# A change to a kernel

A Trainium2 kernel in raw Bass. Each change is traced through the code before it is run; then its result is given, and at the end why.

## The inputs

From the reference program:

~~~python
D_MODEL = 2048
BATCH = 1
SEQ = 512
DEPTH = 1
CHUNK = 64
EPS = 1e-6
SSM_WIDTH = D_MODEL // 4
SSM_GROUP = 16
SSM_GROUPS = SSM_WIDTH // SSM_GROUP
SSM_STATE = 64
MLSTM_WIDTH = D_MODEL - SSM_WIDTH
MLSTM_HEADS = 4
MLSTM_HEAD_DIM = MLSTM_WIDTH // MLSTM_HEADS
CONV_WIDTH = 4
PEER_HEADS = 8
PEER_QUERY_DIM = 256
PEER_NKEYS = 128
PEER_TOPK = 16
PEER_EXPERTS = PEER_NKEYS * PEER_NKEYS
PEER_TOKEN_BLOCK = 128
IN_SPLITS = (SSM_WIDTH, MLSTM_WIDTH, MLSTM_WIDTH, MLSTM_HEADS, MLSTM_HEADS, D_MODEL, D_MODEL)
IN_WIDTH = sum(IN_SPLITS)
IN_OFFSETS = tuple(int(o) for o in np.cumsum(IN_SPLITS)[:-1])
kernel_name = 'hybrid_s5_mlstm_peer_block'
~~~

The reference program's inputs, by name, type and shape:

~~~text
x: float32 [1, 512, 2048]
norm1_g: float32 [1, 2048]
w_in: float32 [1, 2048, 7688]
lam_re: float32 [1, 32, 64]
lam_im: float32 [1, 32, 64]
log_dt: float32 [1, 32]
b_re: float32 [1, 32, 64, 16]
b_im: float32 [1, 32, 64, 16]
c_re: float32 [1, 32, 16, 64]
c_im: float32 [1, 32, 16, 64]
d_skip: float32 [1, 512]
w_glu: float32 [1, 512, 4096]
conv_w: float32 [1, 4, 1536]
conv_b: float32 [1, 1536]
w_q: float32 [1, 4, 384, 384]
w_k: float32 [1, 4, 384, 384]
w_v: float32 [1, 4, 384, 384]
b_i: float32 [1, 4]
b_f: float32 [1, 4]
mh_gain: float32 [1, 1536]
mlstm_skip: float32 [1, 1536]
w_mlstm_out: float32 [1, 1536, 2048]
w_out: float32 [1, 2048, 2048]
norm2_g: float32 [1, 2048]
w_query: float32 [1, 2048, 2048]
key1: float32 [1, 8, 128, 128]
key2: float32 [1, 8, 128, 128]
expert_u: float32 [1, 16384, 2048]
expert_v: float32 [1, 16384, 2048]
norm_f_g: float32 [2048]
~~~

## The kernel

This version passes the check below. Parts that the changes do not touch are left out, as marked.

~~~python
from contextlib import ExitStack
import numpy as np
import concourse.bass as bass
from concourse import mybir
ALU = mybir.AluOpType
ACT = mybir.ActivationFunctionType
AX_X = mybir.AxisListType.X
F32 = mybir.dt.float32
F32R = mybir.dt.float32r
I32 = mybir.dt.int32
U32 = mybir.dt.uint32
P = 128
T = 512
D = 2048
KC = D // P
SSM_W, ML_W, HEADS, HD = 512, 1536, 4, 384
# ... lines 17 to 19 left out
PH, NKEY, TOPK = 8, 128, 16
# ... lines 21 to 24 left out
U_HEAD = 108
# ... lines 26 to 41 left out
O_GLU, O_QKV, O_YB, O_WO, O_UP = 60, 92, 132, 148, 164
V_G1, V_G2, V_GF, V_DSKIP, V_CW, V_CB, V_GAIN, V_SKIP = 0, 16, 32, 48, 52, 100, 112, 124
V_LRE, V_LIM, V_LDT, V_BI, V_BF, N_VEC = 136, 152, 168, 184, 185, 186
# ... lines 45 to 49 left out
def build(nc, a, out_d):
    ctx = ExitStack()
    with ctx:
        base = (nc.sbuf_base + 63) // 64 * 64
        room = nc.sbuf_usable_end - base
        def S(name, shape, dt, kb):
            size = 4 * int(np.prod(shape[1:]))
            assert kb * 1024 + size <= room, (name, kb * 1024 + size, room)
            return nc.alloc_sbuf_tensor_at(name, shape, dt, offset=base + int(kb * 1024))
        def sem(name):
            return ctx.enter_context(nc.semaphore(name))
# ... lines 61 to 63 left out
        vec = S("vec", [P, N_VEC], F32, 202)
# ... lines 65 to 69 left out
        rs = S("rs", [P, T], F32, 205.25)
# ... lines 71 to 73 left out
        xt = S("xt", [P, 2, T], F32, 184)
# ... lines 75 to 134 left out
        h2 = S("h2", [P, KC, T], F32, 48)
        t_hi = S("t_hi", [P, KC, T], F32R, 96)
        t_lo = S("t_lo", [P, KC, T], F32R, 128)
        key_hi = S("key_hi", [P, PH, 2, NKEY], F32R, 160)
        key_lo = S("key_lo", [P, PH, 2, NKEY], F32R, 168)
# ... lines 140 to 145 stand in the diff
        i12 = S("i12", [P, 2, TB, TOPK], F32, 198)
        cand = S("cand", [P, TB, TOPK, TOPK], F32, 88)
        eq = S("eq", [P, TB * TOPK, TOPK], F32, 92)
        tv = S("tv", [P, TB, TOPK], F32, 198.5)
        pos = S("pos", [P, TB, TOPK], U32, 198.75)
# ... lines 151 to 154 left out
        slot = S("slot", [P, 3, TB, PH, TOPK], F32, 176)
# ... lines 156 to 178 left out
        mm = [bank("mm0"), bank("mm1")]
        sb_ = [bank("sc0"), bank("sc1")]
        dn, st = bank("dn"), bank("st")
        pv = [bank("pv0"), bank("pv1")]
        heads_out = [pv[0], pv[1], st]
        qkv_bank = [mm[0], mm[1], sb_[0], sb_[1], mm[0], mm[1], mm[0], mm[1], mm[0], mm[1]]
        bank_parts = [b[:].rearrange("p (t a j) -> p t a j", t=2, a=2) for b in (pv[0], pv[1], sb_[0], sb_[1])]
        vo = [pv[0], pv[1], sb_[0], sb_[1]]
        vo2 = [vo, [mm[0], mm[1], dn, st]]
# ... lines 188 to 197 left out
        hi_done, lo_done = sem("hi_done"), sem("lo_done")
        proj_done, proj_free = sem("proj_done"), sem("proj_free")
# ... lines 200 to 203 left out
        xn_done, ahi_done = sem("xn_done"), sem("ahi_done")
        alo_done = [sem("alo_done0"), sem("alo_done1")]
# ... lines 206 to 225 left out
        key_in, khi_done, klo_done = sem("key_in"), sem("khi_done"), sem("klo_done")
        qp_done, qhi_done, qlo_done = sem("qp_done"), sem("qhi_done"), sem("qlo_done")
# ... lines 228 to 233 left out
        gst_out = [sem("gst_out0"), sem("gst_out1")]
        up_out, up_in = [sem("up_out0"), sem("up_out1")], [sem("up_in0"), sem("up_in1")]
        h2_out, h2_in, g_in = sem("h2_out"), sem("h2_in"), sem("g_in")
        gated_done, acthi_done, actlo_done = sem("gated_done"), sem("acthi_done"), sem("actlo_done")
        v_done, v_free, half_done = sem("v_done"), sem("v_free"), sem("half_done")
# ... lines 239 to 244 stand in the diff
        dve_step, pool_step = sem("dve_step"), sem("pool_step")
        s5_step, ml_step, pk_step = sem("s5_step"), sem("ml_step"), sem("pk_step")
        waited = sem("waited")
        ms_done, msd_done = sem("ms_done"), sem("msd_done")
        block = ctx.enter_context(nc.Block())
        @block.sync
        def _(sp):
# ... lines 252 to 255 left out
            with sp.Fori(1, U_DOWN // 2) as m:
                for k in range(2):
                    sp.wait_ge(hi_done, 2 * m + k - 1)
                    sp.wait_ge(lo_done, 2 * m + k - 1)
                    sp.dma_start(raw[:, k, :], a["stream"][2 * m + k]).then_inc(raw_in[k], 16)
            gg_src = g_d.rearrange("n i (g j) t -> g i n (j t)", j=8)
            def load_down(g, v):
                sp.wait_ge(hi_done, U_DOWN + 8 * g + v - 1)
                sp.wait_ge(lo_done, U_DOWN + 8 * g + v - 1)
                sp.dma_start(raw[:, v % 2, :], a["stream"][U_DOWN + 8 * g + 4 * (v % 2) + v // 2])\
                    .then_inc(raw_in[v % 2], 16)
            for g in range(GROUPS_D - 1):
                for v in range(8):
                    load_down(g, v)
                    if v == 0:
                        sp.wait_ge(proj_done, O_UP + N_UP)
# ... lines 272 to 284 left out
        def _(pool):
# ... lines 286 to 290 left out
            pool.dma_start(vec[:], a["vecs"]).then_inc(vec_in, 16)
# ... lines 292 to 303 left out
            with pool.Fori(0, KC // 2) as p:
                pool.wait_ge(ahi_done, 2 * p + 2)
                pool.tensor_tensor(hn_lo[:, 2 * p + 1, :], x[:, 2 * p + 1, :], hn_hi[:, 2 * p + 1, :].bitcast(F32),
                                   ALU.subtract).then_inc(alo_done[1], 1)
# ... lines 308 to 310 left out
            pool.wait_ge(proj_free, SC)
            with pool.Fori(0, SC) as c:
# ... lines 313 to 320 left out
                pool.tensor_copy(rc[:, 4:5], vec[:, V_DSKIP:V_DSKIP + SC].rearrange("p (c k) -> p c k", k=1)[:, c, :])\
                    .then_inc(chunk_done, 1)
                for k in range(4):
# ... lines 324 to 329 left out
                    pool.tensor_tensor(rin[:, 1, :], ptmp[:, 0, :], ptmp[:, 1, :], ALU.subtract).then_inc(prot_done, 1)
# ... lines 331 to 347 left out
            def conv_lo(h, c):
                pool.wait_ge(xchi_done, 3 * h + c + 1)
                pool.tensor_tensor(xc_lo[:, 3 * h + c, :], xcf[:, c % 2, :],
                                   xc_hi[:, 3 * h + c, :].bitcast(F32), ALU.subtract).then_inc(xclo_done, 1)
            for c in range(HC):
                conv_lo(0, c)
            def glu_block(p, b):
                pool.wait_ge(proj_free, O_GLU + 4 * p + 2 * b + 2)
# ... lines 356 to 378 left out
            def xm_low(h):
                for c in range(HC):
                    pool.wait_ge(xmhi_done, 3 * h + c + 1)
                    pool.tensor_tensor(xm_lo[:, c, :], xmr[:, c, :], xm_hi[:, c, :].bitcast(F32), ALU.subtract)\
# ... lines 383 to 387 left out
            def head(h, first, last, before_last):
                if not first:
# ... lines 390 to 401 left out
                if not first:
# ... lines 403 to 408 left out
                if not first:
# ... lines 410 to 440 left out
            with pool.Fori(0, KC // 2 - 1) as p:
                for b in range(2):
                    add_square(0, 2 * p + b, sq, b)
                    pool.wait_ge(proj_free, O_WO + 2 * p + b + 1)
# ... lines 445 to 447 left out
            def next_lo(m, k):
                nm, nk = (m, 1) if k == 0 else (m + 1, 0)
                pool.wait_ge(hi_done, 2 * nm + nk + 1)
                pool.tensor_tensor(wlo[:, nk, :], raw[:, nk, :], whi[:, nk, :].bitcast(F32), ALU.subtract)\
                    .then_inc(lo_done, 1)
# ... lines 453 to 464 stand in the diff
                    for tb in range(TB):
                        e = eqs[r][:, tb * TOPK:(tb + 1) * TOPK, :]
                        last = pool.tensor_tensor(
                            e, e, i12[:, r, tb, :].unsqueeze(1).to_broadcast([P, TOPK, TOPK]), ALU.mult)
                    last.then_inc(eqm_done, 1)
# ... lines 470 to 476 stand in the diff
                head_lo(hd, (2, 3, 4, 5))
            next_lo(U_FILL // 2, 0)
            indices(PH - 1)
            for jj in (1, 2, 3):
                next_lo((U_FILL + jj) // 2, jj % 2)
            pool.wait_ge(hot_used, 8 + 16 * BLOCKS)
            pool.dma_start(h2[:], h2_d).then_inc(h2_in, 16)
# ... lines 484 to 494 left out
            pool.wait_ge(proj_done, O_UP + N_UP)
# ... lines 496 to 523 left out
        def _(act):
            def met():
                act.wait_ge(const_done, 4)
            def split_hi(m, k, free=None):
# ... lines 528 to 530 left out
                act.activation(whi[:, k, :], raw[:, k, :], ACT.Copy).then_inc(hi_done, 1)
            def next_hi(m, k, free):
                nm, nk = (m, 1) if k == 0 else (m + 1, 0)
                split_hi(nm, nk, free)
            def root(r):
                act.wait_ge(ms_done, r + 1)
                act.activation(rs[:], ms[:], ACT.Ln).then_inc(ln_done, 1)
                act.wait_ge(ln_done, r + 1)
                act.activation(rs[:], rs[:], ACT.Exp, scale=-0.5).then_inc(rt_done, 1)
            act.wait_ge(const_done, 4)
            act.activation(ones_r[:], ones[:], ACT.Copy).then_inc(onesr_done, 1)
# ... lines 542 to 549 left out
            with act.Fori(0, KC) as d:
                met()
                act.wait_ge(xn_done, d + 1)
                act.activation(hn_hi[:, d, :], x[:, d, :], ACT.Copy).then_inc(ahi_done, 1)
            for nu in range(SC):
                next_hi(nu // 2, nu % 2, (proj_done, nu))
                act.wait_ge(proj_done, nu + 1)
                act.activation(uT[:, nu, :], mm[nu % 2][:], ACT.Copy).then_inc(proj_free, 1)
            def spilled(m, k, func):
                next_hi(m, k, (proj_done, 2 * m + k))
                act.wait_ge(proj_done, 2 * m + k + 1)
                act.wait_ge(stage_out[k], 16 * (m - U_XM // 2))
                act.activation(stage[:, k, :], mm[k][:], func).then_inc(proj_free, 1)
                act.wait_ge(proj_free, 2 * m + k + 1)
                act.dma_start(spill[2 * m + k - U_XM], stage[:, k, :]).then_inc(stage_out[k], 16)
            with act.Fori(U_XM // 2, U_Z // 2) as m:
                for k in range(2):
                    spilled(m, k, ACT.Copy)
            act.wait_ge(ge_sem, 1)
            act.activation(gt[0:HEADS, 2, :], gt[0:HEADS, 1, :], ACT.Exp, scale=-1.0).then_inc(ge_sem, 1)
# ... lines 570 to 573 left out
            act.activation(gout[0:HEADS, 2, :], gt[0:HEADS, 0, :], ACT.Exp, scale=-1.0).then_inc(gates_done, 1)
            for k in range(2):
                spilled(U_GA // 2 - 1, k, ACT.Sigmoid)
            with act.Fori(0, SC) as c:
                for k in range(4):
                    m = U_GA // 2 + 4 * c + k
                    spilled(m, 0, ACT.Sigmoid)
                    for r in range(2):
# ... lines 582 to 585 left out
                        act.activation(bus[:, r, :], sb_[r][:], ACT.Copy).then_inc(bus_done, 1)
# ... lines 587 to 591 left out
                act.activation(y_hi[:, c, :], dtmp[:, 0, :], ACT.Copy).then_inc(yhi_done, 1)
            def conv_high(h, c):
# ... lines 594 to 599 left out
                act.activation(xc_hi[:, 3 * h + c, :], xcf[:, c % 2, :], ACT.Copy).then_inc(xchi_done, 1)
# ... lines 601 to 606 left out
            with act.Fori(0, 4) as q:
                for k in range(2):
                    for b in range(2):
                        act.wait_ge(proj_done, O_GLU + 8 * q + 4 * k + 2 * b + 2)
                        act.wait_ge(proj_free, O_GLU + 8 * q + 4 * k + 2 * b - 2)
                        act.activation(sgt[:, b, :], (mm, pv)[b][1][:], ACT.Sigmoid).then_inc(sg_done, 1)
                    split_hi(U_GLU // 2 + q + 1, k, (proj_done, O_GLU + 8 * q + 4 * k + 4))
            def xm_high(h):
                act.wait_ge(xm_in, 16 * h + 16)
                for c in range(HC):
                    act.activation(xm_hi[:, c, :], xmr[:, c, :], ACT.Copy).then_inc(xmhi_done, 1)
# ... lines 618 to 621 left out
            def tail_root(h):
                act.wait_ge(msd_done, h + 1)
                act.activation(rs[:], rd[:], ACT.Ln).then_inc(vln_done, 1)
                act.wait_ge(vln_done, h + 1)
                act.activation(rs[:], rs[:], ACT.Exp, scale=-0.5).then_inc(std_done, 1)
            def tail_high(h):
                for c in range(HC):
                    met()
                    act.wait_ge(hf_done, 3 * h + c + 1)
                    act.activation(xc_hi[:, 3 * h + c, :], hh[:, c, :], ACT.Copy).then_inc(hfhi_done, 1)
            def head(h, first, last):
                def qkv(j):
                    act.wait_ge(proj_done, O_QKV + 10 * h + j + 1)
                    src, scale = qkv_bank[j][:], HD ** -0.5 if 3 <= j < 6 else 1.0
                    dst = q_hi[:, j, :] if j < 3 else k_hi[:, j - 3, :] if j < 6 else v_hi[:, j - 6, :]
                    act.activation(dst, src if j < 6 else src[:, 0:HD], ACT.Copy, scale=scale).then_inc(qkv_hi_done, 1)
# ... lines 638 to 640 left out
                def weighted_high(s):
                    act.wait_ge(pf_done, 4 * h + s + 1)
                    act.activation(p_hi[:, s, P * s:T], pf[:, s % 2, 0:T - P * s], ACT.Copy).then_inc(phi_done, 1)
                qkv(0)
                qkv(1)
                if not last:
                    if not first:
# ... lines 648 to 653 left out
                if not first:
# ... lines 655 to 660 left out
                if not first:
# ... lines 662 to 672 left out
                split_hi(U_QKV // 2 + h + 1, 0, (proj_done, O_QKV + 10 * h + 10))
# ... lines 674 to 678 left out
                if not first:
                    tail_high(h - 1)
            act.wait_ge(proj_done, O_QKV)
# ... lines 682 to 689 left out
            def merged_high(p, k, split=True):
                if split:
                    next_hi(U_YB // 2 + p, k, (proj_done, O_YB + 2 * p + k))
                met()
                act.wait_ge(mt_done, 2 * p + k + 1)
                act.activation(mg_hi[:, 2 * p + k, :], mt[:, k, :], ACT.Copy).then_inc(mghi_done, 1)
# ... lines 696 to 701 left out
            act.wait_ge(mglo_done, KC)
            act.activation(key_hi[:], key_raw[:], ACT.Copy).then_inc(khi_done, 1)
            with act.Fori(0, KC // 2) as p:
                for k in range(2):
                    next_hi(U_WO // 2 + p, k, (proj_done, O_WO + 2 * p + k))
# ... lines 707 to 719 stand in the diff
                    .then_inc(ev_out, 16)
            def stored_up(half, k):
                n = 2 * half + k
                act.wait_ge(proj_done, O_UP + n + 1)
                act.wait_ge(up_out[k], 16 * half)
# ... lines 725 to 751 stand in the diff
                ups(hd)
            for jj in range(4):
                next_hi((U_FILL + jj) // 2, jj % 2, (proj_done, O_UP + N_FILL + jj))
                stored_up((N_FILL + jj) // 2, jj % 2)
                gather_rows(PH, jj)
                if jj == 1:
                    softmax_exp(PH - 1)
                if jj == 2:
                    for v in range(3):
                        act.wait_ge(tr_done, v + 1)
                        act.activation(gate_hi[:, 0:TD] if v == 0 else slot_t[:, v - 1, 0:TD],
                                       (dn, pv[0], pv[1])[v][:, 0:TD], ACT.Copy).then_inc(trc_done, 1)
            with act.Fori(0, BLOCKS // 2) as r2:
                for s2 in range(2):
                    block_no = 2 * r2 + s2
                    act.wait_ge(gst_out[s2], 16 * r2)
                    for s in range(4):
                        m, n = U_HOT // 2 + 2 * block_no + s // 2, 4 * block_no + s
                        next_hi(m, s % 2, (proj_done, O_UP + N_HOT + n))
                        for b in range(4):
                            act.wait_ge(hot_used, 8 + 4 * n + b + 1)
                            act.activation(gst[:, s2, :, 8 * s + 2 * b:8 * s + 2 * b + 2],
                                           bank_parts[b][:, :, 0, :].rearrange("p t j -> p j t"), ACT.Copy)\
# ... lines 775 to 779 left out
            def act_high(par, v, n):
                act.wait_ge(gated_done, n + 1)
                act.activation(actb[:, par, 0, v, :], gl[:, v % 2, :], ACT.Copy).then_inc(acthi_done, 1)
            with act.Fori(0, (U_DOWN - 8 - U_PLAIN) // 4) as r:
                for s in range(4):
                    m, k = U_PLAIN // 2 + 2 * r + s // 2, s % 2
                    next_hi(m, k, (proj_done, O_UP + N_FILL - U_FILL + 2 * m + k))
                    stored_up(m - (U_FILL - N_FILL) // 2, k)
                    gather_rows(N_PLAIN // 4 + r, s)
            for v in range(8):
                m, k = U_DOWN // 2 - 4 + v // 2, v % 2
                next_hi(m, k, (proj_done, O_UP + N_FILL - U_FILL + 2 * m + k))
# ... lines 792 to 800 left out
            act.wait_ge(proj_done, O_UP + N_UP)
            with act.Fori(0, GROUPS_D - 1) as g:
                for v in range(8):
                    down_hi(g, v)
                    met()
# ... lines 806 to 808 left out
            for v in range(8):
                if v < 7:
                    down_hi(GROUPS_D - 1, v)
                if v >= 6:
                    for d in range(8 * v - 48, 8 * v - 40):
# ... lines 814 to 816 left out
                        act.activation(sqf[:, d % 2, :], h2[:, d, :], ACT.Square).then_inc(sq_done, 1)
            root(2)
        @block.vector
        def _(dve):
# ... lines 821 to 837 left out
            def split_lo(m, k):
                dve.wait_ge(hi_done, 2 * m + k + 1)
                dve.tensor_tensor(wlo[:, k, :], raw[:, k, :], whi[:, k, :].bitcast(F32), ALU.subtract)\
                    .then_inc(lo_done, 1)
            def next_lo(m, k):
                nm, nk = (m, 1) if k == 0 else (m + 1, 0)
                split_lo(nm, nk)
# ... lines 845 to 855 left out
            def cols(v0, nv):
                return vec[:, v0:v0 + nv].rearrange("p (d o) -> p d o", o=1)
            dve.wait_ge(vec_in, 16)
            norm_scale(0)
            def xn(d):
                dve.scalar_tensor_tensor(x[:, d, :], x[:, d, :], cols(V_G1, KC)[:, d, :], rs[:],
                                         ALU.mult, ALU.mult).then_inc(xn_done, 1)
            def xlo(d):
                dve.wait_ge(ahi_done, d + 1)
                dve.tensor_tensor(hn_lo[:, d, :], x[:, d, :], hn_hi[:, d, :].bitcast(F32), ALU.subtract)\
                    .then_inc(alo_done[0], 1)
# ... lines 867 to 978 left out
            gi, g1, g2, gf = (gt[0:HEADS, i, :] for i in range(4))
# ... lines 980 to 1002 left out
            dve.tensor_tensor(gi, g1, g2, ALU.add).then_inc(ge_sem, 1)
            for k in range(2):
                next_lo(U_GA // 2 - 1, k)
            with dve.Fori(0, SC) as c:
                one, count = stepper(s5_step, S5_STEPS * c)
                dve.wait_ge(chunk_done, c + 1)
                for k in range(4):
# ... lines 1010 to 1015 left out
                    for lv in range(9):
# ... lines 1017 to 1020 left out
                        one(dve.scalar_tensor_tensor(tc_[:, w:2 * w], tc_[:, 0:w], pcos, dtmp[:, 0, 0:w],
                                                     ALU.mult, ALU.subtract), wait=False)
# ... lines 1023 to 1044 left out
                    dve.tensor_tensor(rout[:, 0, :], dtmp[:, 0, :], dtmp[:, 1, :], ALU.subtract).then_inc(out_r_done, 1)
# ... lines 1046 to 1068 left out
            with dve.Fori(0, 4) as q:
                for k in range(2):
                    for b in range(2):
# ... lines 1072 to 1074 left out
                        dve.tensor_tensor(vt[:, b, :], (mm, pv)[b][0][:], sgt[:, b, :], ALU.mult).then_inc(proj_free, 2)
# ... lines 1076 to 1084 left out
            def scale(one, h, last):
# ... lines 1086 to 1088 left out
            def finish(one, h):
# ... lines 1090 to 1096 left out
                for c in range(HC):
                    dve.wait_ge(hfhi_done, 3 * h + c + 1)
                    dve.tensor_tensor(xc_lo[:, 3 * h + c, :], hh[:, c, :], xc_hi[:, 3 * h + c, :].bitcast(F32),
                                      ALU.subtract).then_inc(hflo_done, 1)
            def head(one, h, first, last):
                def qkv(j):
# ... lines 1103 to 1112 left out
                    ins.then_inc(proj_free, 1)
# ... lines 1114 to 1123 left out
                def weighted_low(s):
                    dve.wait_ge(phi_done, 4 * h + s + 1)
                    dve.tensor_tensor(p_lo[:, s, P * s:T], pf[:, s % 2, 0:T - P * s],
                                      p_hi[:, s, P * s:T].bitcast(F32), ALU.subtract).then_inc(plo_done, 1)
# ... lines 1128 to 1135 left out
                if not first:
# ... lines 1137 to 1141 left out
                if not first:
# ... lines 1143 to 1147 left out
                if not first:
                    scale(one, h - 1, last)
# ... lines 1150 to 1164 left out
                if not first:
# ... lines 1166 to 1188 left out
            scale(one, HEADS - 1, True)
            finish(one, HEADS - 1)
            def merge(p, k, split=True):
                if split:
                    next_lo(U_YB // 2 + p, k)
                dve.wait_ge(yl_in[k], 32 * p + 32)
                dve.wait_ge(proj_done, O_YB + 2 * p + k + 1)
                dve.tensor_tensor(mt[:, k, :], mm[k][:], sbl[:, k, :], ALU.mult).then_inc(proj_free, 1)
                dve.wait_ge(proj_free, O_YB + 2 * p + k + 1)
                dve.tensor_tensor(mt[:, k, :], mt[:, k, :], yal[:, k, :], ALU.add).then_inc(mt_done, 1)
                dve.wait_ge(mghi_done, 2 * p + k + 1)
                dve.tensor_tensor(mg_lo[:, 2 * p + k, :], mt[:, k, :], mg_hi[:, 2 * p + k, :].bitcast(F32),
                                  ALU.subtract).then_inc(mglo_done, 1)
# ... lines 1202 to 1204 left out
                for k in range(2):
                    merge(p, k)
            with dve.Fori(0, KC // 2) as p:
                for k in range(2):
                    next_lo(U_WO // 2 + p, k)
# ... lines 1210 to 1224 stand in the diff
                one(dve.max_index(io_[:, 0:8], vo_[:, 0:8], vals), wait=False)
                one(dve.match_replace(tw[:, 0:width], vo_[:, 0:8], vals, NEG_BIG), apart=True)
                one(dve.max(vo_[:, 8:16], tw[:, 0:width]), apart=True)
                one(dve.max_index(io_[:, 8:16], vo_[:, 8:16], tw[:, 0:width]), apart=True)
            def query_lo(hd):
                for k in range(2):
                    dve.wait_ge(qhi_done, 2 * hd + k + 1)
                    dve.tensor_tensor(qq_lo[:, k, :], pv[k][:], qq_hi[:, k, :].bitcast(F32), ALU.subtract)\
                        .then_inc(qlo_done, 1)
            def picks(one, hd):
# ... lines 1235 to 1245 left out
                dve.tensor_tensor(ge[:], tv[:], tv[:, :, 0:1].to_broadcast([P, TB, TOPK]), ALU.subtract)\
# ... lines 1247 to 1255 left out
            def gates(one, hd):
                dve.wait_ge(gexp_done, hd + 1)
                one(dve.tensor_reduce(gz[:, 0, :], ge[:], AX_X, ALU.add))
                one(dve.reciprocal(gz[:, 1, :], gz[:, 0, :]))
                one(dve.tensor_tensor(slot[:, 0, :, hd, :], ge[:], gz[:, 1, :].unsqueeze(2)
                                      .to_broadcast([P, TB, TOPK]), ALU.mult), wait=False)
                for r in range(2):
                    dve.wait_ge(eqm_done, 2 * hd + r + 1)
# ... lines 1264 to 1270 stand in the diff
                one, count = stepper(pk_step, PICK_STEPS + PK_STEPS * (hd - 1))
                query_lo(hd)
                gates(one, hd - 1)
                picks(one, hd)
                assert count[0] == PK_STEPS, count
            one, count = stepper(pk_step, PICK_STEPS + PK_STEPS * (PH - 1))
            gates(one, PH - 1)
            dve.wait_ge(trc_done, 3)
            dve.tensor_tensor(gate_lo[:, 0:TD], dn[:, 0:TD], gate_hi[:, 0:TD].bitcast(F32), ALU.subtract)\
                .then_inc(glo_done, 1)
            dve.wait_ge(slot_done, 2 * PH)
# ... lines 1282 to 1288 left out
            step(dve.tensor_scalar(idx_f[:, 1, :], j_g, 1.5, 0.25, ALU.subtract, ALU.mult))
# ... lines 1290 to 1319 left out
            dve.wait_ge(lo_done, U_HOT + 1)
            hot_rows(0, 0)
            with dve.Fori(0, BLOCKS // 2 - 1) as r:
                for i in range(8):
                    m = U_HOT // 2 + 4 * r + i // 2
                    next_lo(m, i % 2)
                    hot_rows(8 * r + i + 1, (i + 1) % 2)
                    gather(8 * r + i, i // 4, i % 4)
            for i in range(8):
                r = BLOCKS // 2 - 1
                next_lo(U_HOT // 2 + 4 * r + i // 2, i % 2)
# ... lines 1331 to 1337 left out
            def act_low(par, v, n):
                dve.wait_ge(acthi_done, n + 1)
                dve.tensor_tensor(actb[:, par, 1, v, :], gl[:, v % 2, :], actb[:, par, 0, v, :].bitcast(F32),
                                  ALU.subtract).then_inc(actlo_done, 1)
            def down_lo(g, v):
                split_lo((U_DOWN + v + 1) // 2 + 4 * g, (v + 1) % 2)
            def add_down(g, q):
                for b in range(4):
                    dve.wait_ge(v_done, 16 * g + 4 * q + b + 1)
                    dve.tensor_tensor(h2[:, 4 * q + b, 0:TD], h2[:, 4 * q + b, 0:TD], vo2[q % 2][b][:, 0:TD],
                                      ALU.add).then_inc(v_free, 1)
            def weigh(s, b, fill, first=False):
                dve.wait_ge(gv_in[b], 16 * fill)
                if first:
# ... lines 1352 to 1414 left out
        def _(pe):
            def mm3(out, lh, ll, rh, rl, start, stop):
                pe.matmul(out, lh, rh, start=start, stop=False)
                pe.matmul(out, lh, rl, start=False, stop=False)
                return pe.matmul(out, ll, rh, start=False, stop=stop)
            def w(k, c0, width=P):
                return whi[:, k, c0:c0 + width], wlo[:, k, c0:c0 + width]
            def proj(m, k, o, rh, rl, kc=KC, b=None, c0=0, wait=True):
                if wait:
                    pe.wait_ge(lo_done, 2 * m + k + 1)
                pe.wait_ge(proj_free, o - 1)
                out = mm[k if b is None else b][:]
                for d in range(kc):
                    last = mm3(out, *w(k, c0 + P * d), rh[:, d, :], rl[:, d, :], d == 0, d == kc - 1)
                last.then_inc(proj_done, 1)
            def sum_squares(r):
                pe.wait_ge(qsum_done, (KC + 1) * r)
                pe.matmul(st[:], ones[:], sq_sum[:], start=True, stop=True).then_inc(ssq_done, 1)
# ... lines 1433 to 1436 left out
            pe.wait_ge(lo_done, 1)
            for d in range(KC):
                pe.wait_ge(alo_done[d % 2], d // 2 + 1)
                last = mm3(mm[0][:], *w(0, P * d), hn_hi[:, d, :], hn_lo[:, d, :], d == 0, d == KC - 1)
            last.then_inc(proj_done, 1)
            pe.wait_ge(lo_done, 2)
            for d in range(KC):
                last = mm3(mm[1][:], *w(1, P * d), hn_hi[:, d, :], hn_lo[:, d, :], d == 0, d == KC - 1)
            last.then_inc(proj_done, 1)
# ... lines 1446 to 1477 left out
            pe.wait_ge(proj_free, O_GLU)
            with pe.Fori(0, 4) as q:
                for k in range(2):
                    pe.wait_ge(lo_done, U_GLU + 2 * q + k + 1)
                    for j in range(4):
                        pe.wait_ge(proj_free, O_GLU + 8 * q + 4 * k + 2 * (j // 2) - 2)
# ... lines 1484 to 1486 left out
                        last.then_inc(proj_done, 1)
# ... lines 1488 to 1498 left out
            def head(h, first):
                ma = U_QKV // 2 + h
                o = O_QKV + 10 * h
                def qk(j):
                    if j < 2:
                        pe.wait_ge(proj_free, o + j - 1)
                    elif j < 4:
                        pe.wait_ge(pf_done, 4 * h)
                    else:
                        pe.wait_ge(proj_free, o + j - 3)
                    for d in range(HC):
                        last = mm3(qkv_bank[j][:], *w(j // 3, HD * d + P * (j % 3)), xc_hi[:, 3 * h + d, :],
                                   xc_lo[:, 3 * h + d, :], d == 0, d == HC - 1)
                    last.then_inc(proj_done, 1)
                def value(s):
                    pe.wait_ge(proj_free, o + 6 + s - 1)
                    for d in range(HC):
                        vh, vl = w(0, 3 * HD, HD) if d == 0 else w(1, (2 + d) * HD, HD)
                        ts_ = slice(P * s, P * s + P)
                        last = mm3(mm[s % 2][:, 0:HD], xm_hi[:, d, ts_], xm_lo[:, d, ts_], vh, vl, d == 0, d == HC - 1)
                    last.then_inc(proj_done, 1)
                def scores(s):
                    pe.wait_ge(pf_done, 4 * h + s - 1 if s >= 2 else 4 * h)
                    ks = slice(P * s, P * s + P)
                    for d in range(HC):
                        last = mm3(sb_[s % 2][:, 0:T - P * s], k_hi[:, d, ks], k_lo[:, d, ks],
# ... lines 1525 to 1530 left out
                pe.wait_ge(lo_done, 2 * ma + 1)
# ... lines 1532 to 1534 left out
                if not first:
                    mean(h - 1)
                pe.wait_ge(lo_done, 2 * ma + 2)
                qk(3)
                qk(4)
                if not first:
                    squares(h - 1)
                qk(5)
                pe.wait_ge(proj_free, o + 6)
# ... lines 1544 to 1556 left out
                pe.wait_ge(proj_free, o + 10)
                pe.wait_ge(pv_free, 3 * h)
                pe.wait_ge(hc_done, 3 * h)
                for c in range(HC):
                    cs = slice(P * c, P * c + P)
                    for s in range(TB):
                        last = mm3(heads_out[c][:, P * s:T], v_hi[:, s, cs], v_lo[:, s, cs],
# ... lines 1564 to 1569 left out
            def merged(k, chunks):
                for d in chunks:
                    last = mm3(mm[k][:], *w(k, P * d), xc_hi[:, d, :], xc_lo[:, d, :], d == 0, d == MC - 1)
                return last
            pe.wait_ge(lo_done, U_YB + 1)
# ... lines 1575 to 1577 left out
            pe.wait_ge(lo_done, U_YB + 2)
# ... lines 1579 to 1581 left out
            for k in range(2):
                merged(k, range(MC - HC, MC)).then_inc(proj_done, 1)
            with pe.Fori(1, KC // 2) as p:
                for k in range(2):
                    proj(U_YB // 2 + p, k, O_YB + 2 * p + k, xc_hi, xc_lo, MC)
            pe.wait_ge(mglo_done, KC)
# ... lines 1588 to 1606 stand in the diff
                    for tb in range(TB):
                        ts_ = slice(P * tb, P * tb + P)
# ... lines 1609 to 1616 stand in the diff
                    pe.wait_ge(qlo_done, 2 * PH)
                    for v in range(3):
                        for tb in range(TB - 1):
                            last = pe.transpose((dn, pv[0], pv[1])[v][:, P * tb:P * tb + P],
                                                slot[:, v, tb, :, :].rearrange("p h k -> p (h k)"), ident[:])
                        last.then_inc(tr_done, 1)
                proj((U_FILL + jj) // 2, jj % 2, O_UP + N_FILL + jj, t_hi, t_lo)
            pe.sem_inc(hot_used, 8)
            with pe.Fori(0, BLOCKS) as r:
                for s in range(4):
                    m, k, n = U_HOT // 2 + 2 * r + s // 2, s % 2, 4 * r + s
                    pe.wait_ge(lo_done, 2 * m + k + 1)
                    pe.wait_ge(proj_free, O_UP + N_HOT + n - 1)
                    for d in range(KC):
                        last = mm3(mm[k][:], *w(k, P * d), t_hi[:, d, :], t_lo[:, d, :], d == 0, d == KC - 1)
# ... lines 1632 to 1640 left out
                    last.then_inc(proj_done, 1)
            with pe.Fori(U_PLAIN // 2, U_DOWN // 2) as m:
                for k in range(2):
                    proj(m, k, O_UP + N_FILL - U_FILL + 2 * m + k, t_hi, t_lo)
            def down(g, v):
                q, h, k = v // 2, v % 2, v % 2
                pe.wait_ge(lo_done, U_DOWN + 8 * g + v + 1)
                if v < 2:
                    pe.wait_ge(actlo_done, 8 * g + 4 * v + 4)
                for b in range(4):
                    if h == 0:
                        pe.wait_ge(v_free, 16 * g + 4 * q + b + 1)
                    for jj in range(4):
                        last = mm3(vo2[q % 2][b][:, 0:TD], *w(k, 512 * jj + P * b), actb[:, (g + 1) % 2, 0, 4 * h + jj, :],
                                   actb[:, (g + 1) % 2, 1, 4 * h + jj, :], h == 0 and jj == 0, h == 1 and jj == 3)
# ... lines 1656 to 1662 left out
            with pe.Fori(0, GROUPS_D - 1) as g:
                for v in range(8):
                    if v == 2:
                        pe.wait_ge(proj_free, O_UP + N_UP)
# ... lines 1667 to 1679 left out
            sum_squares(2)
# ... lines 1681 to 1683 left out
def _stream(i):
# ... lines 1685 to 1698 left out
    s[U_WO:U_HEAD] = _blocks(i["w_out"][0])
    up = i["expert_u"][0].reshape(P, P, KC, P).transpose(1, 3, 2, 0).reshape(P, P, UNIT)
    down = i["expert_v"][0].reshape(P, GROUPS_E, 4, 4, 512).transpose(1, 3, 0, 2, 4).reshape(4 * GROUPS_E, P, UNIT)
    heads = s[U_HEAD:U_FILL].reshape(PH, 6, P, UNIT)
    heads[:, 0:2] = _blocks(i["w_query"][0]).reshape(PH, 2, P, UNIT)
    heads[:, 2:6] = up[0:N_FILL].reshape(PH, 4, P, UNIT)
# ... lines 1705 to 1762 left out
~~~

## The check

Each version is built for the chip and then run in the instruction-level simulator with its race detector on. The run must end, and the outputs must be finite and agree with the reference within bounds. A version can fail by a data race, a semaphore race, a deadlock, NaN or inf, wrong values, a read of memory that it has not written, or a refusal by the build. The simulator fills memory that was never written with NaN and refuses most reads of bytes that still belong to an earlier tile.

## Change 1, to the kernel above

~~~diff
--- before.py
+++ after.py
@@ -140,6 +140,7 @@
         key_raw = S("key_raw", [P, PH, 2, NKEY], F32, 188)
         qq_hi = S("qq_hi", [P, 2, T], F32R, 80)
         qq_lo = S("qq_lo", [P, 2, T], F32R, 84)
+        tq = S("tq", [P, 2, T], F32, 176)
         tw = S("tw", [P, 256], F32, 196)
         v12 = S("v12", [P, 2, TB, TOPK], F32, 197)
         i12u = S("i12u", [P, 2, TB, TOPK], U32, 197.5)
@@ -239,6 +240,7 @@
         idx_done, el_in, ac_done, acc_done = sem("idx_done"), sem("el_in"), sem("ac_done"), sem("acc_done")
         gv_in = [sem(f"gv_in{i}") for i in range(3)]
         acct_done, acct_free = sem("acct_done"), sem("acct_free")
+        qc_done, qs_done = sem("qc_done"), sem("qs_done")
         gn_in, upn_in = sem("gn_in"), [sem("upn_in0"), sem("upn_in1")]
         ev_out = sem("ev_out")
         fin_done, fin_out = sem("fin_done"), sem("fin_out")
@@ -453,12 +455,9 @@
             pool.wait_ge(proj_free, O_UP)
             pool.dma_start(h2_d, h2[:]).then_inc(h2_out, 16)
             pool.wait_ge(khi_done, 1)
+            for b in range(2):
+                pool.wait_ge(alo_done[b], KC // 2 * (3 if b == 0 else 2))
             pool.tensor_tensor(key_lo[:], key_raw[:], key_hi[:].bitcast(F32), ALU.subtract).then_inc(klo_done, 1)
-            next_lo(U_HEAD // 2, 0)
-            with pool.Fori(0, KC // 2) as p:
-                pool.wait_ge(ahi_done, KC + 2 * p + 2)
-                pool.tensor_tensor(t_lo[:, 2 * p + 1, :], xt[:, 1, :], t_hi[:, 2 * p + 1, :].bitcast(F32),
-                                   ALU.subtract).then_inc(alo_done[1], 1)
             def indices(hd):
                 for r in range(2):
                     pool.wait_ge(eq_done, 2 * hd + r + 1)
@@ -470,7 +469,8 @@
             def head_lo(hd, units):
                 for n in units:
                     next_lo(U_HEAD // 2 + 3 * hd + n // 2, n % 2)
-            head_lo(0, range(1, 6))
+            pool.wait_ge(lo_done, U_HEAD + 3)
+            head_lo(0, range(2, 6))
             with pool.Fori(1, PH) as hd:
                 head_lo(hd, (0, 1))
                 indices(hd - 1)
@@ -707,13 +707,35 @@
                     act.wait_ge(qsum_done, 2 * p + k)
                     act.wait_ge(proj_free, O_WO + 2 * p + k + 1)
                     act.activation(sq[:, k, :], h2[:, 2 * p + k, :], ACT.Square).then_inc(sq_done, 1)
+            g2 = vec[:, V_G2:V_G2 + KC]
+            act.wait_ge(proj_done, O_UP)
+            for d in range(KC):
+                act.wait_ge(proj_free, O_WO + d + 1)
+                act.activation(t_hi[:, d, :], h2[:, d, :], ACT.Copy, scale=g2[:, d:d + 1]).then_inc(ahi_done, 1)
+                if d == 7:
+                    next_hi(U_HEAD // 2, 0, (proj_done, O_UP))
             root(1)
-            next_hi(U_HEAD // 2, 0, (proj_done, O_UP))
-            with act.Fori(0, KC // 2) as p:
-                for k in range(2):
-                    met()
-                    act.wait_ge(xn_done, KC + 2 * p + k + 1)
-                    act.activation(t_hi[:, 2 * p + k, :], xt[:, k, :], ACT.Copy).then_inc(ahi_done, 1)
+            def norm_high(d):
+                met()
+                act.wait_ge(xn_done, KC + d + 1)
+                if d < KC - 1:
+                    act.wait_ge(qc_done, d + 1)
+                else:
+                    act.wait_ge(qp_done, 2)
+                act.activation(t_hi[:, d, :], xt[:, d % 2, :], ACT.Copy).then_inc(ahi_done, 1)
+            def first_query(k):
+                act.wait_ge(qs_done, k + 1)
+                act.activation(qq_hi[:, k, :], tq[:, k, :], ACT.Copy).then_inc(qhi_done, 1)
+            next_hi(U_HEAD // 2, 1, (qp_done, 1))
+            for d in range(4):
+                norm_high(d)
+            first_query(0)
+            for d in range(4, 12):
+                norm_high(d)
+            next_hi(U_HEAD // 2 + 1, 0, (qp_done, 2))
+            for d in range(12, KC):
+                norm_high(d)
+            first_query(1)
             ev_dst = ev_d.rearrange("(g i j) (q c) -> g q i j c", i=P, j=4, q=4)
             def gather_rows(g, q):
                 act.dma_start(ev_dst[g, q], a["stream"][U_DOWN + 4 * g + q].rearrange("i (j c) -> i j c", j=4))\
@@ -725,27 +747,25 @@
                 act.activation(sgl[:, k, :], mm[k][:], ACT.Gelu_apprx_tanh).then_inc(proj_free, 1)
                 act.wait_ge(proj_free, O_UP + n + 1)
                 act.dma_start(up_d[n], sgl[:, k, :]).then_inc(up_out[k], 16)
-            def queries(hd, first=False):
+            def queries(hd):
                 m = U_HEAD // 2 + 3 * hd
                 for k in range(2):
-                    if k or not first:
-                        next_hi(m, k, (proj_done, O_UP + 4 * hd) if k == 0 else (qp_done, 2 * hd + 1))
+                    next_hi(m, k, (proj_done, O_UP + 4 * hd) if k == 0 else (qp_done, 2 * hd + 1))
                     act.wait_ge(qp_done, 2 * hd + k + 1)
                     act.wait_ge(sco_done, 2 * hd)
                     act.activation(qq_hi[:, k, :], pv[k][:], ACT.Copy).then_inc(qhi_done, 1)
-            def ups(hd):
+            def ups(hd, first=False):
                 m = U_HEAD // 2 + 3 * hd
                 for jj in range(4):
-                    next_hi(m + 1 + jj // 2, jj % 2,
-                            (qp_done, 2 * hd + 2) if jj == 0 else (proj_done, O_UP + 4 * hd + jj))
+                    if jj or not first:
+                        next_hi(m + 1 + jj // 2, jj % 2,
+                                (qp_done, 2 * hd + 2) if jj == 0 else (proj_done, O_UP + 4 * hd + jj))
                     stored_up(2 * hd + jj // 2, jj % 2)
                     gather_rows(hd, jj)
             def softmax_exp(hd):
                 act.wait_ge(gsub_done, hd + 1)
                 act.activation(ge[:], ge[:], ACT.Exp).then_inc(gexp_done, 1)
-            queries(0, first=True)
-            act.wait_ge(klo_done, 1)
-            ups(0)
+            ups(0, first=True)
             with act.Fori(1, PH) as hd:
                 queries(hd)
                 softmax_exp(hd - 1)
@@ -1210,15 +1230,43 @@
                     dve.wait_ge(xr_in[k], 16 * p + 16)
                     dve.wait_ge(proj_done, O_WO + 2 * p + k + 1)
                     dve.tensor_tensor(h2[:, 2 * p + k, :], mm[k][:], xres[:, k, :], ALU.add).then_inc(proj_free, 1)
+            for d in range(KC):
+                dve.wait_ge(ahi_done, KC + d + 1)
+                dve.scalar_tensor_tensor(t_lo[:, d, :], h2[:, d, :], vec[:, V_G2 + d:V_G2 + d + 1],
+                                         t_hi[:, d, :].bitcast(F32), ALU.mult, ALU.subtract).then_inc(alo_done[d % 2], 1)
+                if d == 9:
+                    next_lo(U_HEAD // 2, 0)
             norm_scale(1)
-            with dve.Fori(0, KC // 2) as p:
-                for k in range(2):
-                    dve.wait_ge(alo_done[k], KC // 2 + p)
-                    dve.scalar_tensor_tensor(xt[:, k, :], h2[:, 2 * p + k, :], cols(V_G2, KC)[:, 2 * p + k, :], rs[:],
-                                             ALU.mult, ALU.mult).then_inc(xn_done, 1)
-                dve.wait_ge(ahi_done, KC + 2 * p + 1)
-                dve.tensor_tensor(t_lo[:, 2 * p, :], xt[:, 0, :], t_hi[:, 2 * p, :].bitcast(F32), ALU.subtract)\
-                    .then_inc(alo_done[0], 1)
+            def norm_low(d):
+                dve.wait_ge(ahi_done, 2 * KC + d + 1)
+                dve.tensor_tensor(t_lo[:, d, :], xt[:, d % 2, :], t_hi[:, d, :].bitcast(F32), ALU.subtract)\
+                    .then_inc(alo_done[d % 2], 1)
+            def normed(d):
+                if d >= 2:
+                    dve.wait_ge(alo_done[d % 2], KC + d // 2)
+                dve.scalar_tensor_tensor(xt[:, d % 2, :], h2[:, d, :], vec[:, V_G2 + d:V_G2 + d + 1], rs[:],
+                                         ALU.mult, ALU.mult).then_inc(xn_done, 1)
+                if d:
+                    norm_low(d - 1)
+            def first_scaled(k):
+                dve.wait_ge(qp_done, k + 1)
+                dve.tensor_tensor(tq[:, k, :], pv[k][:], rs[:], ALU.mult).then_inc(qs_done, 1)
+            def first_low(k):
+                dve.wait_ge(qhi_done, k + 1)
+                dve.tensor_tensor(qq_lo[:, k, :], tq[:, k, :], qq_hi[:, k, :].bitcast(F32), ALU.subtract)\
+                    .then_inc(qlo_done, 1)
+            for d in range(4):
+                normed(d)
+            next_lo(U_HEAD // 2, 1)
+            first_scaled(0)
+            for d in range(4, 12):
+                normed(d)
+            first_low(0)
+            for d in range(12, KC):
+                normed(d)
+            norm_low(KC - 1)
+            first_scaled(1)
+            first_low(1)
             def top16(one, vals, vo_, io_):
                 width = vals.shape[-1]
                 one(dve.max(vo_[:, 0:8], vals), apart=True)
@@ -1264,7 +1312,6 @@
                     dve.tensor_reduce(slot[:, 1 + r, :, hd, :], eqs[r].rearrange("p (b k) a -> p b k a", b=TB),
                                       AX_X, ALU.add).then_inc(slot_done, 1)
             one, count = stepper(pk_step, 0)
-            query_lo(0)
             picks(one, 0)
             assert count[0] == PICK_STEPS, count
             with dve.Fori(1, PH) as hd:
@@ -1588,19 +1635,18 @@
             with pe.Fori(0, KC // 2) as p:
                 for k in range(2):
                     proj(U_WO // 2 + p, k, O_WO + 2 * p + k, mg_hi, mg_lo)
-            sum_squares(1)
-            with pe.Fori(0, PH) as hd:
-                m = U_HEAD // 2 + 3 * hd
-                for k in range(2):
-                    pe.wait_ge(lo_done, 2 * m + k + 1)
+            def query(hd, k, first=False):
+                pe.wait_ge(lo_done, U_HEAD + 6 * hd + k + 1)
+                if not first:
                     pe.wait_ge(qlo_done, 2 * hd)
-                    for d in range(KC):
-                        if k == 0:
-                            pe.wait_ge(alo_done[d % 2], KC // 2 + d // 2 + 1)
-                        last = mm3(pv[k][:], *w(k, P * d), t_hi[:, d, :], t_lo[:, d, :], d == 0, d == KC - 1)
-                    last.then_inc(qp_done, 1)
-                proj(m + 1, 0, O_UP + 4 * hd, t_hi, t_lo)
-                pe.wait_ge(klo_done, 1)
+                for d in range(KC):
+                    if first and k == 0:
+                        pe.wait_ge(alo_done[d % 2], KC // 2 + d // 2 + 1)
+                    last = mm3(pv[k][:], *w(k, P * d), t_hi[:, d, :], t_lo[:, d, :], d == 0, d == KC - 1)
+                    if first and k == 1 and d < KC - 1:
+                        last.then_inc(qc_done, 1)
+                last.then_inc(qp_done, 1)
+            def key_scores(hd):
                 for k in range(2):
                     pe.wait_ge(qlo_done, 2 * hd + k + 1)
                     pe.wait_ge(sco_free, 2 * hd)
@@ -1609,8 +1655,29 @@
                         last = mm3(sb_[k][:, ts_], qq_hi[:, k, ts_], qq_lo[:, k, ts_],
                                    key_hi[:, hd, k, :], key_lo[:, hd, k, :], True, True)
                     last.then_inc(sco_done, 1)
+            def head_up(hd, jj):
+                proj(U_HEAD // 2 + 3 * hd + 1 + jj // 2, jj % 2, O_UP + 4 * hd + jj, t_hi, t_lo)
+            query(0, 0, first=True)
+            sum_squares(1)
+            query(0, 1, first=True)
+            pe.wait_ge(lo_done, U_HEAD + 3)
+            pe.wait_ge(proj_free, O_UP - 1)
+            for d in range(KC):
+                pe.wait_ge(alo_done[d % 2], KC + d // 2 + 1)
+                last = mm3(mm[0][:], *w(0, P * d), t_hi[:, d, :], t_lo[:, d, :], d == 0, d == KC - 1)
+            last.then_inc(proj_done, 1)
+            head_up(0, 1)
+            pe.wait_ge(klo_done, 1)
+            key_scores(0)
+            for jj in (2, 3):
+                head_up(0, jj)
+            with pe.Fori(1, PH) as hd:
+                for k in range(2):
+                    query(hd, k)
+                head_up(hd, 0)
+                key_scores(hd)
                 for jj in (1, 2, 3):
-                    proj(m + 1 + jj // 2, jj % 2, O_UP + 4 * hd + jj, t_hi, t_lo)
+                    head_up(hd, jj)
             for jj in range(4):
                 if jj == 3:
                     pe.wait_ge(slot_done, 2 * PH)
~~~

### Trace

1. The diff in order.
- `tq` is new at 176 KiB, [P,2,T] F32.
- `qc_done` and `qs_done` are new semaphores.
- Pool: `key_lo` now waits on both `alo_done`. Pool loses its odd `t_lo` work and units 109 and 110.
- ACT: raw `t_hi = h2*g2` is made before `root(1)`, then normalised `t_hi`. `first_query` reads `tq`. `queries(0)` and `act.wait_ge(klo_done, 1)` are removed.
- DVE: raw `t_lo`, then `normed`/`norm_low`, `first_scaled` and `first_low`. `query_lo(0)` is removed.
- PE: query 0 runs on raw t, `sum_squares(1)` sits between its halves, and head 0 is peeled.

2. Space and arithmetic. `tq` takes 2*512*4 = 4096 bytes, 176..180 KiB. That lies after `key_lo` (168..176), below `xt` (184..188), and inside `slot` (176..182). `slot` is first written by DVE in `gates`, after `picks(0)` has waited `sco_done` 2; PE's scores raise that only after `qlo_done` 2 from `first_low(1)`, which itself waited `qhi_done` 2, so both readers of `tq` are past. `rs` varies only along tokens, the free axis of `pv[k]`, so scaling after the product equals the normalised query. The DVE multiply has one PSUM input, which the Trainium skill's PSUM page permits.

3. Counts. `alo_done[b]` is 8 after the first norm, 16 after raw `t_lo`, 24 after `norm_low`. `ahi_done` is 16, 32, 48. Query(0,0) at d=0 waits `alo_done[0]` >= 9 and at d=15 `alo_done[1]` >= 16: the raw values. The peeled up-projection waits 17 to 24: the normalised ones.

4. Could raw `t_hi` overwrite something still in use? ACT waits `proj_done` >= O_UP, and its preceding squares loop took it past `proj_free` waits for the `h2` chunks. Raw `t_lo` follows `ahi_done` 17 to 32. The addresses of `sq` and `mg_hi` are left out.

5. Could normalising destroy raw t before query(0,1) reads it? `norm_high(d)` waits `qc_done` d+1, attached to the third matmul of chunk d, and for d=15 `qp_done` 2. The Trainium skill's TensorE page states that MATMULs start and complete in program order, so query(0,0) is past as well. `norm_low(d)` follows `ahi_done` 33+d. Closed for d=0, 7 and 15.

6. `xt` has two slots. `normed(2)` waits `alo_done[0]` >= 17, which is `norm_low(0)`, and that followed ACT's read. `normed(15)` waits `alo_done[1]` >= 23, which is `norm_low(13)`. Both readers are past.

7. Is there a cycle? Unit 108 is split in the WO loop. ACT splits 109 after d=7, and DVE takes its low half after d=9, before `norm_scale(1)`. PE query(0,0) needs `lo_done` 109 and raw t; `sum_squares(1)` needs `qsum_done`, then query(0,1) needs `lo_done` 110. ACT splits unit 110 after `qp_done` 1, DVE makes its low half after `normed(3)`. `normed(3)` contains `norm_low(2)`, which needs `norm_high(2)` and `qc_done` 3; PE is already in query(0,1). `first_query(0)` needs `first_scaled(0)`, then `norm_high(4)` needs `normed(4)`, whose `norm_low(3)` follows after `norm_high(3)`. At 12, ACT splits 111 after `qp_done` 2. The tail is `norm_low(15)`, `first_scaled(1)`, `first_query(1)`, `first_low(1)`. No cycle.

8. Weight units. Pool `head_lo(0, range(2, 6))` makes units 111 to 114; DVE made 109 and 110. Pool waits `lo_done` >= U_HEAD+3 = 111 first, so increments from the two engines do not mix. SP's load of 111 waits counts 110. Closed.

9. What did the removed `act.wait_ge(klo_done, 1)` order? `klo_done` marks the end of pool's read of `key_raw` (188..196 KiB) into `key_lo`. An ACT wait on it can only guard an ACT write. After it come `whi` and `sgl` in `stored_up`, then `qq_hi` of head 1, `ge` and ACT's later writes. `qq_hi` and all that follows it, `ge` included, come after the scores, which PE computes after `klo_done`. `whi` is weight storage in use throughout. That leaves `sgl`, whose allocation is left out; a home inside `key_raw` would explain the wait.

10. Does another path order pool's read before the first `sgl` write? The new `ups(0, first=True)` at jj=0 skips `next_hi` and enters `stored_up(0, 0)`, which waits `proj_done` >= O_UP+1 and `up_out[0]` >= 0. That projection waits `lo_done` 111 (DVE's unit 110), `proj_free` O_UP-1, and `alo_done` up to 24, all DVE increments now. PE's `klo_done` wait comes only after `head_up(0, 1)`. Nothing runs from pool's `key_lo` to that write. In the old code unit 110 and odd `t_lo` came from pool, issued after `key_lo`, so even the indirect path has gone.

11. Do the times overlap? Pool now starts `key_lo` only at `alo_done[0]` >= 24, after `norm_low(14)`. It has 2048 elements per partition; the Trainium skill's GPSIMD page measures 4497 ns for a two-input tensor op of that size. After `norm_low(15)` PE has only the last chunk's three matmuls left, and ACT only `first_query(1)`. ACT's Gelu into `sgl[:, 0, :]` can land while pool is still reading. If `sgl` shares those bytes, this is an unordered write against a read, and `key_lo` may also be wrong.

12. Remaining places. `activation(..., ACT.Copy, scale=g2[:, d:d + 1])` uses a per-partition scale, which the ScalarE page allows. `qq_lo` for head 1 is rewritten after head 0's scores through PE order and `qp_done`. `gsub` and `picks` follow the scores.

13. Weighing. The handshakes on t, `xt`, `tq` and the weights hold. The open place is the dropped `klo_done` wait ahead of the first `sgl` write, with pool's read of `key_raw` moved late. The address of `sgl` is not printed, yet the old wait has no other evident purpose. The forecast is a data race, with a pass if `sgl` lies elsewhere.

Verdict before the run: it fails with a data race (chance of passing: 40 in 100).

### Result

The version read memory that it had not written, or went out of bounds.

~~~text
RuntimeError: Attempt to read data for sbuf tensor key_raw_128 (id: 85) accessed memory that's potentially conflicting with
  - sgl_145 (line 58, 
~~~

## Trying a fix

Steps 9 to 11 found it: the message, cut after `(line 58, `, names `key_raw_128`, read by pool into `key_lo`, and `sgl_145`, written by ACT in `stored_up`. The deleted `klo_done` wait must stand before `ups(0, first=True)`, covering every later `sgl` write in ACT order.

~~~diff
--- before.py
+++ after.py
@@ -766,4 +766,5 @@
                 act.wait_ge(gsub_done, hd + 1)
                 act.activation(ge[:], ge[:], ACT.Exp).then_inc(gexp_done, 1)
+            act.wait_ge(klo_done, 1)
             ups(0, first=True)
             with act.Fori(1, PH) as hd:
~~~

The first `sgl` write now follows pool's last read of `key_raw`. No cycle arises: `key_lo` needs `khi_done` and `alo_done` 24 and 16, all reached without ACT passing the new wait, and `first_query(1)` is already issued. `klo_done` is raised only once, so its count holds. The remaining risk is a second overlap with left-out storage, such as that of `tq` or the early raw `t_hi`. A pass is likely. Chance of passing: 85 in 100.

The patched version passed the check.

The pass confirms that the wait alone answers the refusal, and that neither the build nor the run showed a deadlock or a second fault. It is a cure: ACT's first `sgl` write now comes after pool's read; the patched version was not run on a chip. Given up is any overlap of `key_lo` with head 0's first Gelu. Whether the late pool waits on `alo_done` are needed was not tested alone.

## Why change 1 failed

The deciding rule, that most reads of bytes holding another tile's data are refused, comes from the check's description, and the message shows that this read was one of them. The address of `sgl` is left out, so that it shares bytes with `key_raw` rests on the message. In the passing kernel ACT's wait on `klo_done` protected these bytes, and pool made `key_lo` before its odd `t_lo` chunks and unit 109. A chip is exposed too (not run): the Trainium skill's overview calls unsynced concurrent access to one memory a real hazard, and `key_lo` could take Gelu values.

The trace in hindsight. Steps 9 to 11 reach the cause, and the patched version bears them out. Step 13 fails in naming the result: "The forecast is a data race". It assumed that unordered access to overlapping allocations shows first as a race. The check's description says the simulator refuses most reads of bytes that still belong to an earlier tile, and here that refusal came first.

Step 11 pictured the write landing "while pool is still reading"; the message reports the conflict at the read: when the simulator checked that read, `sgl` was already the last writer of those bytes. Step 10's "all DVE increments now" is too wide: the first eight counts of `alo_done[1]` include pool's, from the first norm, and `proj_free` counts ACT's copies too. All of these precede `key_lo`, so the step's conclusion stands. Step 9's "can only guard an ACT write" is too narrow as a rule: a wait on ACT also orders what ACT's later increments release on other engines. The verdict also left much weight on a pass, though step 9 had already set aside `whi` and `ge` and left only `sgl` for the removed wait to guard.

To carry over. When a change deletes a wait that guarded a read, find every write that the wait ordered and that may reuse the bytes, and look for another path that orders it after the read. Where the two have different tensor names, this simulator may refuse the read where a race report was expected.
